# A change to a kernel

A Trainium2 kernel in raw Bass for eight cores. Each change is traced through the code before it is run; then its result is given, and at the end why.

## The inputs

From the reference program:

~~~python
D_MODEL = 2048
BATCH = 4
SEQ = 4096
DEPTH = 1
CONV_WIDTH = D_MODEL // 2
CONV_KERNEL = 31
ATTN_WIDTH = D_MODEL - CONV_WIDTH
N_HEADS = 16
HEAD_DIM = ATTN_WIDTH // N_HEADS
MIX_WIDTH = CONV_WIDTH + ATTN_WIDTH
DILATED_PATTERNS = ((128, 1), (512, 4), (2048, 16))
SPLITS = (CONV_WIDTH, CONV_WIDTH, CONV_WIDTH, ATTN_WIDTH, ATTN_WIDTH, ATTN_WIDTH, ATTN_WIDTH)
IN_WIDTH = sum(SPLITS)
SPLIT_POINTS = tuple(int(i) for i in np.cumsum(SPLITS)[:-1])
RMS_EPS = 1e-6
LN_EPS = 1e-5
MASK_VALUE = -1e30
def setup_inputs(seed: int = 0) -> dict:
    key = jax.random.key(seed)
    ks = jax.random.split(key, 13)
    f32 = jnp.float32
    nrm = lambda k, shape, scale: jax.random.normal(k, shape, f32) * scale
    return {
        "x": nrm(ks[0], (BATCH, SEQ, D_MODEL), 1.0),
        "norm_g": 1.0 + nrm(ks[1], (DEPTH, D_MODEL), 0.02),
        "w_in": nrm(ks[2], (DEPTH, D_MODEL, IN_WIDTH), D_MODEL ** -0.5),
        "conv_w": nrm(ks[3], (DEPTH, CONV_KERNEL, CONV_WIDTH), CONV_KERNEL ** -0.5),
        "conv_b": nrm(ks[4], (DEPTH, CONV_WIDTH), 0.01),
        "conv_norm_g": 1.0 + nrm(ks[5], (DEPTH, CONV_WIDTH), 0.02),
        "conv_norm_b": nrm(ks[6], (DEPTH, CONV_WIDTH), 0.01),
        "conv_pw_w": nrm(ks[7], (DEPTH, CONV_WIDTH, CONV_WIDTH), CONV_WIDTH ** -0.5),
        "conv_pw_b": nrm(ks[8], (DEPTH, CONV_WIDTH), 0.01),
        "q_norm_g": 1.0 + nrm(ks[9], (DEPTH, HEAD_DIM), 0.02),
        "k_norm_g": 1.0 + nrm(ks[10], (DEPTH, HEAD_DIM), 0.02),
        "w_out": nrm(ks[11], (DEPTH, MIX_WIDTH, D_MODEL), MIX_WIDTH ** -0.5),
    }
~~~

## The kernel

This version passes the check below. Parts that the changes do not touch are left out, as marked.

~~~python
import numpy as np
import ml_dtypes
from contextlib import ExitStack
import concourse.bass as bass
import concourse.mybir as mybir
from concourse.bass_utils import run_bass_kernel_spmd
F32 = mybir.dt.float32
BF16 = mybir.dt.bfloat16
ALU = mybir.AluOpType
AF = mybir.ActivationFunctionType
D = 2048
S = 4096
NB = 4
TPC = 2048
TB = 1024
IN_W = 7168
COL = dict(val=0, glu=1024, gate=2048, q=3072, k=4096, v=5120, bg=6144)
RMS_EPS = 1e-6
LN_EPS = 1e-5
SB_BASE = 16512
SB_END = 229344
NVT = 45
def by_place(ap):
    return ap.rearrange("p (r j) -> p r j", r=16)
def in_time(ap):
    return ap.rearrange("p (r j) -> p j r", r=16)
def by_time(ap):
    return ap.rearrange("p (j r) -> p r j", r=16)
def sl(start, count, step=1):
    return slice(start, start + (count - 1) * step + 1, step)
class Signal:
    def __init__(self, sem, step, known):
        self.sem, self.step, self.known = sem, step, known
        self.n, self.values = 0, {}
    def tick(self, *key):
        self.n += self.step
        self.values[key] = self.n
        return self.sem, self.step
    def at(self, *key):
        return self.sem, self.known.get(key, 1)
    def now(self):
        return self.sem, self.n
class Signals:
    def __init__(self, nc, es, known):
        self.nc, self.es, self.known, self.all = nc, es, known, {}
    def make(self, name, step=1):
        s = Signal(self.es.enter_context(self.nc.semaphore(name)), step, self.known.get(name, {}))
        self.all[name] = s
        return s
    def table(self):
        return {n: s.values for n, s in self.all.items()}
class Psum:
    def __init__(self, sg, known):
        self.full_sem = [sg.make(f"psum_full{u}").sem for u in range(12)]
        self.free_sem = [sg.make(f"psum_free{u}").sem for u in range(12)]
        self.before, self.place, self.known = [None] * 8, {}, known
        self.uses = [0] * 12
    def take(self, key, unit):
        banks = (unit,) if unit < 8 else (2 * unit - 16, 2 * unit - 15)
        held = {self.before[b] for b in banks if self.before[b]}
        self.uses[unit] += 1
        self.place[key] = (unit, self.uses[unit])
        for b in banks:
            self.before[b] = self.place[key]
        return [(self.free_sem[u], n) for u, n in sorted(held)]
    def unit(self, key):
        return (self.place.get(key) or self.known[key])[0]
    def filled(self, key):
        return self.full_sem[self.unit(key)], 1
    def freed(self, key):
        return self.free_sem[self.unit(key)], 1
    def full(self, key):
        unit, n = self.known.get(key, (8, 1))
        return self.full_sem[unit], n
    def done(self, key):
        unit, n = self.known.get(key, (8, 1))
        return self.free_sem[unit], n
class Mem:
    def __init__(self, nc):
        self.nc, self.n = nc, 0
    def at(self, name, shape, dt, off):
        self.n += 1
        size = int(np.prod(shape[1:])) * (2 if dt == BF16 else 4)
        end = off + (size + 31) // 32 * 32
        assert end <= SB_END, (name, end)
        return self.nc.alloc_sbuf_tensor_at(f"{name}_{self.n}", list(shape), dt, offset=off), end
def build_once(known, known_units):
    nc = bass.Bass("TRN2", target_bir_lowering=False)
    dt_in = lambda name, shape, dt=F32: nc.dram_tensor(name, list(shape), dt, kind="ExternalInput").ap()
# ... lines 90 to 104 left out
    out_d = nc.dram_tensor("out", [TPC, D], F32, kind="ExternalOutput").ap()
    kT_s = nc.dram_tensor("kT_s", [8, 128, 2 * TPC], BF16, kind="Internal").ap()
    v_s = nc.dram_tensor("v_s", [8, 2, 256, 8, 132], BF16, kind="Internal").ap()
    h_s = nc.dram_tensor("h_s", [128, 16, TB], BF16, kind="Internal").ap()
    u_s = nc.dram_tensor("u_s", [2, 4, 32, 4, 264], BF16, kind="Internal").ap()
    sw_s = nc.dram_tensor("sw_s", [2, 4, 32, 4, 256], BF16, kind="Internal").ap()
    d_s = nc.dram_tensor("d_s", [4, 1, TB], F32, kind="Internal").ap()
    es = ExitStack()
    sg = Signals(nc, es, known)
    P = Psum(sg, known_units)
    mem = Mem(nc)
    pos = SB_BASE
    def keep(name, shape, dt):
        nonlocal pos
        t, pos = mem.at(name, shape, dt, pos)
        return t
    hTA = keep("hT", [128, 16, TB], BF16)
    wbuf, wpw = [], []
    for i in range(3):
        wpw.append(mem.at(f"wbufpw{i}", [128, 8, 1024], BF16, pos)[0])
        wbuf.append(keep(f"wbuf{i}", [128, 16, 512], BF16))
    hTB = mem.at("hTB", [128, 16, TB], BF16, pos)[0]
    mixT = keep("mixT", [128, 16, TB], BF16)
    ident = keep("ident", [128, 128], BF16)
    onesbd = keep("onesbd", [128, 128], BF16)
# ... lines 130 to 136 left out
    u_tail = keep("u_tail", [128, 8, 4, 8], BF16)
    arena = pos
    wkv3 = mem.at("wkv3", [128, 16, 512], BF16, SB_END - 16384)[0]
    htail = mem.at("htail", [128, 16, 32], BF16, SB_END - 16384 - 1024)[0]
    wkv = wbuf + [wkv3]
    masks = mem.at("masks", [128, 4, 1024], BF16, SB_END - 8192)[0]
    def region(specs, start):
        out, p = {}, start
        for name, count, shape, dt in specs:
            ts = []
            for i in range(count):
                t, p = mem.at(name + (str(i) if count > 1 else ""), shape, dt, p)
                ts.append(t)
            out[name] = ts if count > 1 else ts[0]
        return out, p
    NORM_SPEC = [("xt", 3, [128, D], F32), ("xn", 2, [128, D], BF16), ("gbt", 1, [128, D], F32), ("ss", 2, [128, 1], F32),
                 ("rs", 2, [128, 1], F32)]
    KV_SPEC = [("vnat", 1, [128, 8, 8, 2, 66], BF16), ("ksq", 2, [128, TB], BF16), ("kln", 2, [128, TB], F32),
               ("kTo", 2, [128, TB], BF16)]
    kvb, p0 = region(KV_SPEC, arena)
    nb, p1 = region(NORM_SPEC, p0)
    assert p1 <= SB_END - 16384 - 1024
    cvy, py = region([("y", 1, [128, 32, 256], F32)], arena)
    y = cvy["y"]
    cvb, pc = region([("ybf", 2, [128, 4, 256], BF16), ("ysq", 2, [128, 4, 256], BF16), ("th", 1, [128, TB], F32),
                      ("ubf", 2, [128, 4, 264], BF16), ("us", 2, [128, 4, 264], BF16), ("wt", 2, [128, 144, 32], BF16)], py)
    lnb, pl = region([("mean", 1, [128, 256], F32),
                      ("tmp", 1, [128, 256], F32), ("rstd", 1, [128, 256], F32), ("swb", 2, [128, 4, 256], BF16),
                      ("swT", 1, [128, 8, TB], BF16)], py + 16384)
    qb, pq = region([("qsq", 2, [128, TB], BF16), ("qln", 1, [128, TB], F32)], pl)
    assert max(pc, pq) <= SB_END - 8192
    atb, pa = region([("bth", 1, [128, TB], F32), ("inv", 1, [128, TB], F32), ("den", 2, [128, 2, 8], F32),
                      ("rden", 2, [128, 2, 8], F32)], arena)
    otb, _ = region([("xr", 6, [128, 512], F32), ("ot", 4, [128, 512], F32)], pa)
    atb2, pa = region([("kTw", 2, [128, 3 * TB], BF16), ("vt", 2, [128, NVT, 132], BF16), ("pt", 6, [128, 1024], BF16),
                       ("acc", 4, [128, TB], F32), ("sgb", 2, [128, TB], BF16)], pa)
    atb.update(atb2)
    assert pa <= SB_END - 8192
    PP = [nc.alloc_psum_tensor(f"PP{i}", [128, 1024], F32) for i in range(4)]
    PPb = [t.bitcast(BF16) for t in PP]
    def bank(b):
        return PP[b // 2][:, (b % 2) * 512:(b % 2) * 512 + 512]
    def bank_bf(b):
        return PPb[b // 2][:, (b % 2) * 1024:(b % 2) * 1024 + 1024].rearrange("p (c t) -> p c t", c=8)
    def pair(key):
        return PP[P.unit(key) - 8]
    ident_in = sg.make("ident_in", 16)
    consts_in = sg.make("consts_in", 16)
    masks_in = sg.make("masks_in", 16)
    kv_w_in = [sg.make(f"kv_w_in{i}", 16) for i in range(4)]
    w_in_slot = [sg.make(f"w_in{i}", 16) for i in range(3)]
    x_in = [sg.make(f"x_in{i}", 16) for i in range(3)]
    gb_in = sg.make("gb_in", 16)
    s0_ss = sg.make("s0_ss")
# ... lines 191 to 228 left out
    inv_in = sg.make("inv_in", 16)
    scale_made = sg.make("scale_made")
    mixb_made = sg.make("mixb_made")
    xr_in = [sg.make(f"xr_in{i}", 16) for i in range(6)]
    ot_made = sg.make("ot_made")
# ... lines 234 to 239 left out
        loads += [("out", b, "out", i) for i in range(4)]
    order = {k: n for n, k in enumerate(loads)}
    def weight(stage, blk, kind, i=0):
        n = order[stage, blk, kind, i]
        return (wpw if kind == "pw" else wbuf)[n % 3], w_in_slot[n % 3].at(n), n
    ORDER = (0, 1, 3, 2)
    HOF = {0: hTB, 1: hTA, 3: hTB, 2: hTA}
    def norm_sp(e):
        for n in range(32):
            blk, tt = ORDER[n // 8], n % 8
            if n >= 3:
                e.wait_ge(*s0_xn.at(n - 3))
            for h in range(2):
                rows = sl(blk * TB + 2 * tt + h, 64, 16)
                e.dma_start(out=nb["xt"][n % 3][64 * h:64 * h + 64, :], in_=xe[rows, :]
                            ).then_inc(*(x_in[n % 3].tick(n) if h else x_in[n % 3].tick(n, 0)))
            if n == 0:
                e.dma_start(out=nb["gbt"][:], in_=gb).then_inc(*gb_in.tick())
            if n >= 2:
                yield
    def norm_act(e):
        for it in range(34):
            if it >= 2:
                n = it - 2
                blk, tt = ORDER[n // 8], n % 8
# ... lines 265 to 271 left out
            if it < 32:
                i = it % 2
                e.wait_ge(*x_in[it % 3].at(it))
                if it >= 2:
                    e.wait_ge(*P.full(("tr", it - 2, 1)))
# ... lines 277 to 307 left out
                e.wait_ge(*s0_xn.at(n))
                for half in range(2):
                    key = ("tr", n, half)
                    for s in P.take(key, 6 + half):
                        e.wait_ge(*s)
                    for c8 in range(8):
                        c = half * 8 + c8
                        m = e.transpose(out=bank_bf(6 + half)[:, c8, :], in_=nb["xn"][n % 2][:, c * 128:(c + 1) * 128],
                                        identity=ident[:])
                    m.then_inc(*P.filled(key))
            yield
    def norm_steps(bg, i, slot):
        if slot % 2 if 0 < i < 3 else i == 0 and slot % 2 == 0:
            next(bg, None)
    def first_steps(bg, cb, tt):
        if tt < 7 if cb == 0 else tt % 2:
            next(bg, None)
    def v_order(i):
        return [(cb, tt) for cb in range(2) for tt in range(8)] if i == 0 else [(cb, tt) for tt in range(8) for cb in range(2)]
    def kv_pe(e, i, bg):
        blk = ORDER[i]
        H = HOF[blk]
        if i == 0:
            for _ in range(3):
                next(bg)
        for n, (cb, tt) in enumerate(v_order(i)):
            e.wait_ge(*P.done(("tr", 8 * i + tt, 0)))
            e.wait_ge(*P.done(("tr", 8 * i + tt, 1)))
            if i == 0 and tt == 0:
                e.wait_ge(*kv_w_in[cb].at())
            key, b = ("v", blk, cb, tt), n % 6
            for s in P.take(key, b):
                e.wait_ge(*s)
            for c in range(16):
                m = e.matmul(bank(b), lhsT=H[:, c, tt * 128:(tt + 1) * 128], rhs=wkv[cb][:, c, :],
                             start=(c == 0), stop=(c == 15))
            m.then_inc(*P.filled(key))
            if i == 0:
                first_steps(bg, cb, tt)
            elif cb == 1:
                norm_steps(bg, i, tt)
        def proj(hp, half):
            key = ("k", blk, hp)
            if half == 0:
                if i == 0 and hp % 4 == 0:
                    e.wait_ge(*kv_w_in[2 + hp // 4].at())
                for s in P.take(key, 8 + hp % 2):
                    e.wait_ge(*s)
            for c in range(16):
                m = e.matmul(pair(key)[:, half * 512:half * 512 + 512], lhsT=wkv[2 + hp // 4][:, c, (hp % 4) * 128:(hp % 4) * 128 + 128],
                             rhs=H[:, c, half * 512:half * 512 + 512], start=(c == 0), stop=(c == 15))
            if half == 1:
                m.then_inc(*P.filled(key))
# ... lines 361 to 364 left out
        for hp in range(8):
# ... lines 366 to 378 left out
    def kv_act(e, i, bg):
        blk = ORDER[i]
        if i == 0:
            for _ in range(3):
                next(bg)
        for cb, tt in v_order(i):
            if i == 0:
                first_steps(bg, cb, tt)
            elif cb == 0:
                norm_steps(bg, i, tt)
            if cb == 0:
                if tt == 0 and i:
                    e.wait_ge(*v_stored.at(ORDER[i - 1]))
                key = ("v", blk, 0, tt)
# ... lines 393 to 395 left out
        for hp in range(8):
# ... lines 397 to 411 left out
    def kv_dve(e, i, bg):
        blk = ORDER[i]
        vnat = kvb["vnat"]
        ones_v = vnat[:].rearrange("p g t h e -> p (g t h) e")[:, :, 64:66]
        if i == 0:
            for _ in range(3):
                next(bg)
        for cb, tt in v_order(i):
            if i == 0:
                first_steps(bg, cb, tt)
            elif cb == 0:
                norm_steps(bg, i, tt)
            if cb == 1:
                if tt == 0 and i:
                    e.wait_ge(*v_stored.at(ORDER[i - 1]))
                if tt == 0 and i in (0, 2):
                    e.memset(ones_v, 1.0).then_inc(*(ones_set.tick(2) if i else ones_set.tick(0, 0)))
                if tt == 0 and i == 0:
                    e.wait_ge(*consts_in.at())
                    e.wait_ge(*ones_set.now())
# ... lines 432 to 437 left out
        for hp in range(8):
# ... lines 439 to 453 left out
    def kv_sp(e, i, bg):
        blk = ORDER[i]
        if i == 0:
            for _ in range(2):
                next(bg, None)
        for cb, tt in v_order(i):
            if i == 0:
                first_steps(bg, cb, tt)
            elif cb == 0:
                norm_steps(bg, i, tt)
            if i == 2 and cb == 0:
                for half in range(2):
                    e.wait_ge(*P.done(("tr", 23, half)))
                e.dma_start(out=h_s[:, 2 * tt:2 * tt + 2], in_=hTB[:, 2 * tt:2 * tt + 2]
                            ).then_inc(*(h_stored.tick() if tt == 7 else h_stored.tick(tt)))
        e.wait_ge(*ones_set.at(i // 2 * 2))
        for cb, tt in v_order(i):
            e.wait_ge(*P.done(("v", blk, cb, tt)))
        for h in range(2):
            e.dma_start(out=v_s[:, h, blk * 64:blk * 64 + 64].rearrange("g j t e -> j g (t e)"),
                        in_=kvb["vnat"][64 * h:64 * h + 64].rearrange("p g t h e -> p g (t h e)")
                        ).then_inc(*(v_stored.tick(blk) if h else v_stored.tick(blk, 0)))
        for hp in range(8):
            norm_steps(bg, i, 8 + hp)
            e.wait_ge(*P.done(("k", blk, hp)))
            e.dma_start(out=kT_s[hp, :, blk * TB:(blk + 1) * TB],
                        in_=kvb["kTo"][hp % 2][:]).then_inc(*k_stored[hp % 2].tick(blk, hp))
    def of_phase(ap, q):
        return ap.rearrange("p (s q j) -> p q j s", q=4, j=64)[:, q]
    def by_steps(ap):
        return ap.rearrange("p (j s) -> p s j", s=4)
    def conv_pe(e, blk):
        def proj(kind, c, u):
            wb, w_ok, n = weight("conv", blk, kind, c // 4)
            e.wait_ge(*w_ok)
            key = (kind, blk, c)
            for s in P.take(key, u):
                e.wait_ge(*s)
            for half in range(2):
                for ck in range(16):
                    m = e.matmul(pair(key)[:, half * 512:half * 512 + 512], lhsT=wb[:, ck, (c % 4) * 128:(c % 4) * 128 + 128],
                                 rhs=hTA[:, ck, half * 512:half * 512 + 512], start=(ck == 0), stop=(ck == 15))
            m.then_inc(*P.filled(key))
            w_last[n] = key
        def halo(wi):
            for kind, name, b in (("hv", "val", 4), ("hg", "glu", 5)):
                wb, w_ok, n = weight("conv", blk, name, wi)
                e.wait_ge(*w_ok)
                key = (kind, wi)
                for s in P.take(key, b):
                    e.wait_ge(*s)
                for j in range(4):
                    for ck in range(16):
                        m = e.matmul(bank(b)[:, 32 * j:32 * j + 32], lhsT=wb[:, ck, j * 128:(j + 1) * 128],
                                     rhs=htail[:, ck, :], start=(ck == 0), stop=(ck == 15))
                m.then_inc(*P.filled(key))
        def conv(c):
            key = ("cv", blk, c)
            for s in P.take(key, 10):
                e.wait_ge(*s)
            e.wait_ge(*u_in[c % 2].at(blk, c))
            e.wait_ge(*wt_made.at(blk, c))
            wt = cvb["wt"][c % 2][:].rearrange("k (x p) c -> k x (p c)", p=4)
            for g in range(4):
                for d in range(9):
                    m = e.matmul(pair(key)[:, 256 * g:256 * g + 256], lhsT=wt[:, 9 * g + d, :],
                                 rhs=cvb["us"][c % 2][:, g, 8 - d:264 - d], start=(d == 0), stop=(d == 8))
            m.then_inc(*P.filled(key))
        def stats(c):
            for kind, tile, ok, b in (("S", "ybf", ybf_made, 6), ("Q", "ysq", ysq_made, 7)):
# ... lines 524 to 527 left out
                for g in range(4):
                    m = e.matmul(bank(b)[:, 0:256], lhsT=onesq[:], rhs=cvb[tile][c % 2][:, g, :],
                                 start=(c == 0 and g == 0), stop=(c == 7 and g == 3))
                if c == 7:
                    m.then_inc(*P.filled((kind, blk)))
# ... lines 533 to 539 left out
        for c in range(8):
            if blk == 2 and c == 4:
                halo(1)
            proj("val", c, 8)
# ... lines 544 to 570 left out
    def conv_act(e, blk):
# ... lines 572 to 575 left out
        else:
            e.wait_ge(*mixb_made.at(2, 7, 1))
        def squares(c):
            e.wait_ge(*P.done(("cv", blk, c)))
            if c >= 2:
                e.wait_ge(*stat_added.at(blk, c - 2))
            e.copy(out=cvb["ybf"][c % 2][:], in_=y[:, 4 * c:4 * c + 4, :]).then_inc(*ybf_made.tick(blk, c))
            e.activation(out=cvb["ysq"][c % 2][:], in_=y[:, 4 * c:4 * c + 4, :], func=AF.Square).then_inc(*ysq_made.tick(blk, c))
        def gate(c):
            e.wait_ge(*P.full(("gate", blk, c)))
            e.activation(out=mixT[:, c, :], in_=pair(("gate", blk, c))[:], func=AF.Silu).then_inc(*P.freed(("gate", blk, c)))
        for c in range(8):
            if c:
                e.wait_ge(*u_made.at(blk, c - 1))
            if blk == 2 and c % 4 == 0:
                wi = c // 4
                e.wait_ge(*P.full(("hg", wi)))
# ... lines 593 to 621 left out
    def conv_dve(e, blk):
# ... lines 623 to 626 left out
        def tap_weights(c):
            if c >= 2:
                e.wait_ge(*P.full(("cv", blk, c - 2)))
            e.tensor_tensor(out=cvb["wt"][c % 2][:], in0=identq[:].unsqueeze(1).to_broadcast([128, 144, 32]),
                            in1=taps[:, c, :].unsqueeze(2).to_broadcast([128, 144, 32]), op=ALU.mult).then_inc(*wt_made.tick(blk, c))
        def taken(c):
            e.wait_ge(*P.full(("cv", blk, c)))
            e.tensor_tensor(out=y[:, 4 * c:4 * c + 4, :], in0=pair(("cv", blk, c))[:].rearrange("p (g j) -> p g j", g=4),
                            in1=vecq[:, 0, 4 * c:4 * c + 4].unsqueeze(2).to_broadcast([128, 4, 256]),
                            op=ALU.add).then_inc(*P.freed(("cv", blk, c)))
# ... lines 637 to 640 left out
        for c in range(8):
            ub = cvb["ubf"][c % 2]
            if blk == 2 and c % 4 == 0:
                wi = c // 4
                e.wait_ge(*P.done(("hg", wi)))
# ... lines 646 to 665 left out
            e.tensor_copy(out=u_tail[:, c], in_=ub[:, :, 256:264]).then_inc(*u_made.tick(blk, c))
            if c == 1 and blk == 3:
                for n in range(4):
                    e.wait_ge(*ot_out[n].at(2, 28 + n))
# ... lines 670 to 684 left out
        def each(ap):
            return ap[:].unsqueeze(1).to_broadcast([128, 4, 256])
        def scaled(c):
            yc = y[:, 4 * c:4 * c + 4, :]
            e.tensor_tensor(out=yc, in0=yc, in1=each(mean), op=ALU.subtract).then_inc(*y_centred.tick(blk, c))
            e.wait_ge(*y_centred.now())
            if c == 0:
                e.wait_ge(*rstd_made.at(blk))
            e.tensor_tensor(out=yc, in0=yc, in1=each(rstd), op=ALU.mult).then_inc(*y_scaled.tick(blk, c))
        for c in range(8):
            scaled(c)
    def pw_dve(e, blk):
        for c in range(8):
            e.wait_ge(*P.done(("gate", blk, c)))
        for co in range(8):
            key = ("pw", blk, co)
            e.wait_ge(*P.full(key))
            for q in range(4):
                out = mixT[:, co, :].rearrange("p (s q j) -> p q s j", q=4, j=64)[:, q]
                m = e.scalar_tensor_tensor(out=out, in0=by_steps(pair(key)[:, 256 * q:256 * q + 256]), scalar=pwb[:, co:co + 1],
                                           in1=out, op0=ALU.add, op1=ALU.mult)
            m.then_inc(*P.freed(key))
# ... lines 707 to 749 left out
        for hp in range(8):
# ... lines 751 to 762 left out
    def q_act(e, blk, hp):
        key, qn, i = ("q", blk, hp), ("qn", blk, hp), hp % 2
        e.wait_ge(*P.full(key))
        if hp >= 2:
            e.wait_ge(*P.full(("qn", blk, hp - 2)))
        e.activation(out=qb["qsq"][i][:], in_=pair(key)[:], func=AF.Square).then_inc(*qsq_made.tick(blk, hp))
        e.wait_ge(*P.full(qn))
        if hp:
            e.wait_ge(*P.done(("q", blk, hp - 1)))
        e.activation(out=qb["qln"][:], in_=pair(qn)[:], func=AF.Ln, bias=RMS_EPS, scale=1.0 / 64).then_inc(*P.freed(qn))
        e.wait_ge(*P.done(qn))
        e.activation(out=qb["qln"][:], in_=qb["qln"][:], func=AF.Exp, scale=-0.5).then_inc(*qexp_made.tick(blk, hp))
    def q_dve(e, blk, hp):
        key = ("q", blk, hp)
        e.wait_ge(*qexp_made.at(blk, hp))
        e.scalar_tensor_tensor(out=mixT[:, 8 + hp, :], in0=pair(key)[:], scalar=qkg[:, 0:1], in1=qb["qln"][:],
                               op0=ALU.mult, op1=ALU.mult).then_inc(*P.freed(key))
    NSTEP = 48
    LAG = 2
    def step_of(k):
        return k // 6, k % 6 // 3, (2, 1, 0)[k % 3]
    def queries(ap, c):
        return ap.rearrange("p (s c v j) -> p c s v j", s=4, c=2, v=2)[:, c]
    def sums(ap):
        return ap.rearrange("p (s v j) -> p s v j", s=4, v=2)
    def units(c, pat):
        every = slice(0, 4)
        if pat == 2:
            a = [(64 * (2 * s + v), 64, 4 * s + 2 * c + v, 16, 21 + 8 * v + 2 * s + c, slice(s, s + 1), slice(v, v + 1), slice(0, 64))
                 for s in range(4) for v in range(2)]
            two = [(4 * s + 2 * c + v, 4 * v + 2 * s + c, slice(s, s + 3, 2), slice(v, v + 1)) for s in range(2) for v in range(2)]
            return a + [(512 + 128 * n, 128, 2 * TB + r, 8, 37 + t, s, v, slice(0, 64))
                        for n, (r, t, s, v) in enumerate(two)]
        if pat == 1:
            return [(512 * v + col, n, 2 * TB + 2 * c + v + 512 * m, 4, 13 + 4 * m + 2 * v + c, every, slice(v, v + 1), j)
                    for v in range(2) for col, n, m, j in ((0, 128, -1, slice(0, 32)), (128, 256, 0, slice(0, 64)),
                                                           (384, 128, 1, slice(32, 64)))]
        both = slice(0, 2)
        ends = [(0, 64, 2 * TB - 128, 1, 0, every, both, slice(0, 8)), (64, 64, 2 * TB + 896, 1, 8, every, both, slice(56, 64))]
        return ends + [(128 + 128 * t, 128, 2 * TB + 128 * t, 1, t + 1, every, both, slice(8 * t, 8 * t + 16)) for t in range(7)]
    def attn_pe(e, blk):
        def scores(k):
# ... lines 805 to 814 left out
            for at in units(c, pat):
                col, n, k0, step, _, ss, vs, js = at
                for h in range(2):
                    hb = 64 * h
                    last[h] = e.matmul(pair(("s", blk, k, h))[:, col:col + n],
                                       lhsT=atb["kTw"][hp % 2][hb:hb + 64, sl(k0, 128, step)],
                                       rhs=queries(mixT[hb:hb + 64, 8 + hp, :], c)[:, ss, vs, js], start=True, stop=True)
            for h in range(2):
                last[h].then_inc(*P.filled(("s", blk, k, h)))
        def values(k):
            hp, c, pat = step_of(k)
            if k % 6 == 0:
                e.wait_ge(*vt_in[hp % 2].at(blk, hp))
            for h in range(2):
                key = ("o", blk, hp, h, c)
                if pat == 2:
                    for s in P.take(key, 4 + h):
                        e.wait_ge(*s)
                e.wait_ge(*mask_made.at(blk, k, h))
                todo = units(c, pat)
                for u, at in enumerate(todo):
                    col, n, _, _, tile, ss, vs, js = at
                    m = e.matmul(sums(bank(4 + h))[:, ss, vs, js],
                                 lhsT=atb["vt"][hp % 2][:, tile, 2 * h:2 * h + 128],
                                 rhs=atb["pt"][(2 * k + h) % 6][:, col:col + n],
                                 start=(pat == 2 and u == 0), stop=(pat == 0 and u == len(todo) - 1), skip_group_check=True)
                m.then_inc(*(P.filled(key) if pat == 0 else pv_made.tick(blk, k, h)))
        def gate(k):
# ... lines 843 to 851 left out
                m = e.matmul(bank(6 + half), lhsT=wb[:, c, (hp % 4) * 128:(hp % 4) * 128 + 128],
                             rhs=hTA[:, c, half * 512:half * 512 + 512], start=(c == 0), stop=(c == 15))
            if part % 3 == 2:
                m.then_inc(*P.filled(key))
                w_last[n] = key
        for k in range(NSTEP + LAG):
            if k < NSTEP:
                scores(k)
                gate(k)
            if k >= LAG:
                values(k - LAG)
    def acc_of(hp, h):
        return atb["acc"][hp % 2 * 2 + h]
    def half_of(ap, c):
        return ap.rearrange("p (s c x) -> p c s x", s=4, c=2)[:, c]
    def attn_act(e, blk):
        e.wait_ge(*P.done(("pw", blk, 6)))
        e.wait_ge(*P.done(("pw", blk, 7)))
        for k in range(NSTEP + LAG):
            for h in range(2):
                if k < NSTEP:
                    key = ("s", blk, k, h)
                    e.wait_ge(*P.full(key))
                    if k >= 3:
                        hp, c, pat = step_of(k - 3)
                        e.wait_ge(*(P.full(("o", blk, hp, h, c)) if pat == 0 else pv_made.at(blk, k - 3, h)))
                    e.activation(out=atb["pt"][(2 * k + h) % 6][:], in_=pair(key)[:], func=AF.Exp,
                                 scale=0.125).then_inc(*P.freed(key))
            if k >= LAG and (k - LAG) % 3 == 2:
                hp, c, _ = step_of(k - LAG)
                key = ("o", blk, hp, 0, c)
                if hp >= 2:
                    e.wait_ge(*mixb_made.at(blk, hp - 2, 0))
                e.wait_ge(*P.full(key))
                e.copy(out=half_of(acc_of(hp, 0)[:], c), in_=bank(4).rearrange("p (s x) -> p s x", s=4)).then_inc(*P.freed(key))
            if k % 3 == 0 and k:
                hp, half = (k - 3) // 6, (k - 3) % 6 // 3
                key = ("bg", blk, hp, half)
                e.wait_ge(*P.full(key))
                if hp:
                    e.wait_ge(*P.done(("bg", blk, hp - 1, half)))
                e.activation(out=atb["bth"][:, 512 * half:512 * half + 512], in_=bank(6 + half), func=AF.Tanh,
                             scale=0.5).then_inc(*gate_tanh.tick(blk, hp, half))
    def attn_dve(e, blk):
        if blk == 2:
            e.wait_ge(*masks_in.at())
        for k in range(NSTEP + LAG + 8):
            for h in range(2):
                if k < NSTEP:
                    _, c, pat = step_of(k)
                    p = atb["pt"][(2 * k + h) % 6]
                    e.wait_ge(*P.done(("s", blk, k, h)))
                    e.tensor_tensor(out=p[:], in0=p[:], in1=masks[:, (2 + c, 1, 0)[pat], :],
                                    op=ALU.mult).then_inc(*mask_made.tick(blk, k, h))
                if h == 0 and LAG <= k < NSTEP + LAG and (k - LAG) % 3 == 2:
                    hp, c, _ = step_of(k - LAG)
                    key = ("o", blk, hp, 1, c)
                    if hp >= 2:
                        e.wait_ge(*mixb_made.at(blk, hp - 2, 1))
                    e.wait_ge(*P.full(key))
                    e.tensor_copy(out=half_of(acc_of(hp, 1)[:], c),
                                  in_=bank(5).rearrange("p (s x) -> p s x", s=4)).then_inc(*P.freed(key))
            if k >= 9 and (k - 9) % 6 == 0 and (k - 9) // 6 < 8:
                hp = (k - 9) // 6
                e.wait_ge(*den_in.at(blk, hp))
                e.reciprocal(out=atb["rden"][hp % 2][:], in_=atb["den"][hp % 2][:]).then_inc(*rden_made.tick(blk, hp))
            if k >= 12 and k % 6 in (0, 2, 3):
                hp, inv = (k - 12) // 6, atb["inv"]
                if k % 6 == 0:
                    e.wait_ge(*inv_in.at(blk, hp))
                    e.scalar_tensor_tensor(out=inv[:], in0=atb["sgb"][hp % 2][:], scalar=0.5, in1=inv[:], op0=ALU.mult,
                                           op1=ALU.mult).then_inc(*scale_made.tick(blk, hp))
                else:
                    h = k % 6 - 2
                    rows = slice(64 * h, 64 * h + 64)
                    e.wait_ge(*scale_made.at(blk, hp))
                    e.tensor_tensor(out=mixT[rows, 8 + hp, :], in0=acc_of(hp, h)[rows, :], in1=inv[rows, :],
                                    op=ALU.mult).then_inc(*mixb_made.tick(blk, hp, h))
            if k % 3 == 0 and 3 <= k <= NSTEP:
                hp, half = (k - 3) // 6, (k - 3) % 6 // 3
                key, cs = ("bg", blk, hp, half), slice(512 * half, 512 * half + 512)
                e.wait_ge(*gate_tanh.at(blk, hp, half))
                e.scalar_tensor_tensor(out=atb["sgb"][hp % 2][:, cs], in0=atb["bth"][:, cs], scalar=1.0, in1=bank(6 + half),
                                       op0=ALU.add, op1=ALU.mult).then_inc(*P.freed(key))
    def attn_sp(e, blk):
        e0 = blk * TB
        lo = e0 - 2 * TB
        def load_k(hp):
            e.dma_start(out=atb["kTw"][hp % 2][:], in_=kT_s[hp, :, lo:e0 + TB]).then_inc(*k_in[hp % 2].tick(blk, hp))
        def rows_of(hp, first, count):
            return v_s[hp].rearrange("h j t e -> h (j t) e")[:, first // 2:(first + count) // 2, :]
        def load_v16(hp):
            vt, sig = atb["vt"][hp % 2], vt_in[hp % 2]
            e.dma_start(out=vt[:, 21:37].rearrange("p (h t) e -> p h (t e)", h=2),
                        in_=rows_of(hp, lo, 2 * TB).rearrange("h (p t) e -> p h (t e)", t=8)).then_inc(*sig.tick(blk, hp, 5))
            e.dma_start(out=vt[:, 37:45].rearrange("p (h t) e -> p h (t e)", h=2),
                        in_=rows_of(hp, e0, TB).rearrange("h (p t) e -> p h (t e)", t=4)).then_inc(*sig.tick(blk, hp, 6))
        def load_v4(hp):
            vt, sig = atb["vt"][hp % 2], vt_in[hp % 2]
            for h in range(2):
                e.dma_start(out=vt[:, 9:21].rearrange("p (m h t) e -> p h m (t e)", m=3, h=2)[:, h],
                            in_=rows_of(hp, e0 - 512, 1536)[h].rearrange("(m p t) e -> p m (t e)", m=3, t=2)
                            ).then_inc(*sig.tick(blk, hp, 1 + h))
        def load_v1(hp):
            vt, sig = atb["vt"][hp % 2], vt_in[hp % 2]
            for h in range(2):
                e.dma_start(out=vt[sl(h, 64, 2), 0:9], in_=rows_of(hp, e0 - 128, 1152)[h].rearrange("(t p) e -> p t e", p=64)
                            ).then_inc(*(sig.tick(blk, hp) if h else sig.tick(blk, hp, 0)))
# ... lines 960 to 966 left out
        for hp in range(2):
# ... lines 968 to 971 left out
        for hp in range(8):
            i = hp % 2
            if hp + 2 < 8:
                for h in range(2):
                    e.wait_ge(*pv_made.at(blk, 6 * hp + 3, h))
                load_v16(hp + 2)
                for h in range(2):
                    e.wait_ge(*P.full(("s", blk, 6 * hp + 5, h)))
                load_k(hp + 2)
                for h in range(2):
                    e.wait_ge(*pv_made.at(blk, 6 * hp + 4, h))
                load_v4(hp + 2)
            for h in range(2):
                e.wait_ge(*P.done(("o", blk, hp, h, 1)))
                row = 64 - h
                e.dma_start(out=atb["den"][i][:, h, :], in_=acc_of(hp, h)[row:row + 1, :].rearrange("o (p x) -> o p x", x=8)
                            ).then_inc(*(den_in.tick(blk, hp) if h else den_in.tick(blk, hp, 0)))
            if hp + 2 < 8:
                load_v1(hp + 2)
            e.wait_ge(*rden_made.at(blk, hp))
            e.dma_start(out=d_s[2 * i:2 * i + 2].rearrange("h o (p x) -> (o p) h x", x=8),
                        in_=atb["rden"][i][:]).then_inc(*den_out.tick(blk, hp))
            if hp:
                e.wait_ge(*mixb_made.at(blk, hp - 1, 1))
            e.wait_ge(*den_out.now())
            for h in range(2):
                e.dma_start(out=atb["inv"][64 * h:64 * h + 64, :], in_=d_s[2 * i + h].partition_broadcast(64)
                            ).then_inc(*(inv_in.tick(blk, hp) if h else inv_in.tick(blk, hp, 0)))
    def out_pe(e, blk):
        def tile(n, chunks):
            cb, tt = n // 8, n % 8
            wb, w_ok, wn = weight("out", blk, "out", cb)
            if tt == 0 and chunks[0] == 0:
                e.wait_ge(*w_ok)
            key, b = ("out", blk, n), n % 6
# ... lines 1007 to 1011 left out
            if chunks[-1] == 15:
                m.then_inc(*P.filled(key))
                w_last[wn] = key
        e.wait_ge(*mixb_made.at(blk, 5, 1))
        for n in range(6):
            tile(n, range(14))
        e.wait_ge(*mixb_made.at(blk, 6, 1))
        for n in range(6):
            tile(n, range(14, 15))
        e.wait_ge(*mixb_made.at(blk, 7, 1))
        for n in range(32):
            tile(n, range(15, 16) if n < 6 else range(16))
    def out_dve(e, blk):
        for n in range(32):
            key = ("out", blk, n)
            e.wait_ge(*xr_in[n % 6].at(blk, n))
            if n >= 4:
                e.wait_ge(*ot_out[n % 4].at(blk, n - 4))
            e.wait_ge(*P.full(key))
            e.tensor_tensor(out=otb["ot"][n % 4][:], in0=bank(n % 6), in1=otb["xr"][n % 6][:],
                            op=ALU.add).then_inc(*P.freed(key))
    def out_act(e, blk):
        for n in range(32):
            e.wait_ge(*P.done(("out", blk, n)))
            for h in range(2):
                rows = sl((blk - 2) * TB + 2 * (n % 8) + h, 64, 16)
                key = (blk, n) if h else (blk, n, 0)
                e.dma_start(out=out_d[rows, n // 8 * 512:n // 8 * 512 + 512],
                            in_=otb["ot"][n % 4][64 * h:64 * h + 64, :]).then_inc(*ot_out[n % 4].tick(*key))
    def out_sp(e, blk):
        for h in range(2):
            e.wait_ge(*P.full(("s", blk, 47, h)))
        for n in range(32):
            if n >= 6:
                e.wait_ge(*P.done(("out", blk, n - 6)))
            for h in range(2):
                rows = sl(blk * TB + 2 * (n % 8) + h, 64, 16)
                key = (blk, n) if h else (blk, n, 0)
                e.dma_start(out=otb["xr"][n % 6][64 * h:64 * h + 64, :],
                            in_=xe[rows, n // 8 * 512:n // 8 * 512 + 512]).then_inc(*xr_in[n % 6].tick(*key))
            if blk == 2 and n >= 8 and n % 2 == 0 and n < 24:
                if n == 8:
                    e.wait_ge(*P.full(("bg", 2, 7, 1)))
# ... lines 1055 to 1057 left out
    with es, nc.Block() as block:
        @block.tensor
        def _(e):
            e.wait_ge(*ident_in.at())
            norm = norm_pe(e)
            for i in range(4):
                kv_pe(e, i, norm)
            for blk in (2, 3):
                conv_pe(e, blk)
                q_pe(e, blk)
                pw_pe(e, blk)
                attn_pe(e, blk)
                out_pe(e, blk)
        @block.scalar
        def _(e):
            e.dma_start(out=ident[:], in_=ident_d).then_inc(*ident_in.tick())
            for n, (dst, src) in enumerate(((onesbd, onesbd_d), (onesq, onesq_d), (identq, identq_d),
                                            (vecq, vecq_d), (pwb, pwb_d), (qkg, qkg_d), (flag, flag_d))):
                e.dma_start(out=dst[:], in_=src).then_inc(*(consts_in.tick() if n == 6 else consts_in.tick(n)))
            norm = norm_act(e)
            for i in range(4):
                kv_act(e, i, norm)
            e.wait_ge(*consts_in.at())
            for blk in (2, 3):
                conv_act(e, blk)
                for hp in range(8):
                    q_act(e, blk, hp)
                attn_act(e, blk)
                out_act(e, blk)
        @block.vector
        def _(e):
            norm = norm_dve(e)
            for i in range(4):
                kv_dve(e, i, norm)
                if i == 0:
                    e.wait_ge(*consts_in.at())
                    e.wait_ge(*taps_in.at())
                    e.tensor_scalar(out=taps[:], in0=taps[:], scalar1=0.5, scalar2=None, op0=ALU.mult).then_inc(*taps_made.tick())
            for blk in (2, 3):
                conv_dve(e, blk)
                for hp in range(8):
                    q_dve(e, blk, hp)
                pw_dve(e, blk)
                attn_dve(e, blk)
                out_dve(e, blk)
        @block.gpsimd
        def _(e):
            for n, kind in enumerate(("v", "v", "k", "k")):
                if n:
                    e.wait_ge(*x_in[2 * n % 3].at(2 * n))
                first = COL[kind] + n % 2 * 512
                e.dma_start(out=wkv[n][:], in_=w_in[:, first:first + 512].rearrange("(c p) n -> p c n", p=128)
                            ).then_inc(*kv_w_in[n].tick())
            e.dma_start(out=taps[:], in_=taps_d).then_inc(*taps_in.tick())
            for n, (stage, blk, kind, i) in enumerate(loads):
                if n < 2:
                    e.wait_ge(*P.full(("v", 2, n, 7)))
                elif n == 2:
                    e.wait_ge(*P.full(("k", 2, 3)))
                else:
                    e.wait_ge(*P.full(w_last[n - 3]))
                if kind == "pw":
                    dst, src = wpw[n % 3], pw_d
                elif kind == "out":
                    dst, src = wbuf[n % 3], w_out[:, i * 512:i * 512 + 512]
                else:
                    dst, src = wbuf[n % 3], w_in[:, COL[kind] + i * 512:COL[kind] + i * 512 + 512]
                e.dma_start(out=dst[:], in_=src.rearrange("(c p) n -> p c n", p=128)).then_inc(*w_in_slot[n % 3].tick(n))
        @block.sync
        def _(e):
            norm = norm_sp(e)
            next(norm)
            for i in range(4):
                kv_sp(e, i, norm)
            for blk in (2, 3):
                conv_sp(e, blk)
                attn_sp(e, blk)
                out_sp(e, blk)
            for n in range(4):
                e.wait_ge(*ot_out[n].at(2, 28 + n))
                e.wait_ge(*ot_out[n].at(3, 28 + n))
    return nc, sg.table(), P.place
def build_program():
    _, known, units = build_once({}, {})
    return build_once(known, units)[0]
def _masks():
# ... lines 1144 to 1158 left out
    for c in range(2):
        places = np.array([4 * (u // 2) + 2 * c + u % 2 for u in range(8)])
        r8, j8 = np.repeat(places, 8)[None, :], np.tile(np.arange(8), 8)[None, :]
        r16, j16 = np.repeat(places, 16)[None, :], np.tile(np.arange(16), 8)[None, :]
# ... lines 1163 to 1167 left out
def _taps(w):
    a = np.zeros((4, 32, 8, 4, 9, 4), np.float32)
    wg = w.reshape(31, 8, 4, 32)
    for q in range(4):
        for d in range(9):
            for p in range(4):
                k = 30 - (4 * d + p - q)
                if 0 <= k <= 30:
                    a[q, :, :, :, d, p] = wg[k].transpose(2, 0, 1)
    return np.ascontiguousarray(a.reshape(128, 8, 144))
def _consts():
    bf = ml_dtypes.bfloat16
    onesbd = np.zeros((128, 128), np.float32)
    onesbd[:64, :64] = 1
    onesbd[64:, 64:] = 1
    return dict(masks=_masks().astype(bf), ident=np.eye(128, dtype=np.float32).astype(bf),
                onesbd=onesbd.astype(bf), onesq=np.kron(np.eye(4, dtype=np.float32), np.ones((32, 32), np.float32)).astype(bf),
                identq=np.tile(np.eye(32, dtype=np.float32), (4, 1)).astype(bf))
def kernel(x, norm_g, w_in, conv_w, conv_b, conv_norm_g, conv_norm_b, conv_pw_w, conv_pw_b,
# ... lines 1187 to 1189 left out
    cq = lambda v: np.tile(f(v)[0].reshape(32, 32).T, (4, 1))
    cm = lambda v: np.ascontiguousarray(f(v)[0].reshape(8, 128).T)
    shared = dict(
# ... lines 1193 to 1197 left out
        qkg=np.ascontiguousarray(np.stack([np.tile(f(q_norm_g)[0], 2), np.tile(f(k_norm_g)[0], 2)], axis=1)),
# ... lines 1199 to 1219 left out
~~~

## The check

Each version is built for the chip and then run in the instruction-level simulator with its race detector on. The run must end, and the outputs must be finite and agree with the reference within bounds. A version can fail by a data race, a semaphore race, a deadlock, NaN or inf, wrong values, a read of memory that it has not written, or a refusal by the build. The simulator fills memory that was never written with NaN and refuses most reads of bytes that still belong to an earlier tile.

## Change 1, to the kernel above

~~~diff
--- before.py
+++ after.py
@@ -165,11 +165,11 @@
                       ("swT", 1, [128, 8, TB], BF16)], py + 16384)
     qb, pq = region([("qsq", 2, [128, TB], BF16), ("qln", 1, [128, TB], F32)], pl)
     assert max(pc, pq) <= SB_END - 8192
-    atb, pa = region([("bth", 1, [128, TB], F32), ("inv", 1, [128, TB], F32), ("den", 2, [128, 2, 8], F32),
-                      ("rden", 2, [128, 2, 8], F32)], arena)
+    atb, pa = region([("bth", 1, [128, TB], F32), ("inv", 1, [128, TB], F32), ("den", 2, [64, 2, 16], F32),
+                      ("rden", 2, [64, 2, 16], F32)], arena)
     otb, _ = region([("xr", 6, [128, 512], F32), ("ot", 4, [128, 512], F32)], pa)
     atb2, pa = region([("kTw", 2, [128, 3 * TB], BF16), ("vt", 2, [128, NVT, 132], BF16), ("pt", 6, [128, 1024], BF16),
-                       ("acc", 4, [128, TB], F32), ("sgb", 2, [128, TB], BF16)], pa)
+                       ("acc", 6, [128, TB], F32), ("sgb", 2, [128, TB], BF16)], pa)
     atb.update(atb2)
     assert pa <= SB_END - 8192
     PP = [nc.alloc_psum_tensor(f"PP{i}", [128, 1024], F32) for i in range(4)]
@@ -249,6 +249,10 @@
             blk, tt = ORDER[n // 8], n % 8
             if n >= 3:
                 e.wait_ge(*s0_xn.at(n - 3))
+            if n == 2:
+                e.wait_ge(*kv_w_in[0].at())
+            if n == 8:
+                e.wait_ge(*kv_w_in[2].at())
             for h in range(2):
                 rows = sl(blk * TB + 2 * tt + h, 64, 16)
                 e.dma_start(out=nb["xt"][n % 3][64 * h:64 * h + 64, :], in_=xe[rows, :]
@@ -317,10 +321,10 @@
                     m.then_inc(*P.filled(key))
             yield
     def norm_steps(bg, i, slot):
-        if slot % 2 if 0 < i < 3 else i == 0 and slot % 2 == 0:
+        if slot % 2 if 0 < i < 3 else i == 0:
             next(bg, None)
     def first_steps(bg, cb, tt):
-        if tt < 7 if cb == 0 else tt % 2:
+        if tt < 6 if cb == 0 else tt == 7:
             next(bg, None)
     def v_order(i):
         return [(cb, tt) for cb in range(2) for tt in range(8)] if i == 0 else [(cb, tt) for tt in range(8) for cb in range(2)]
@@ -861,7 +865,7 @@
             if k >= LAG:
                 values(k - LAG)
     def acc_of(hp, h):
-        return atb["acc"][hp % 2 * 2 + h]
+        return atb["acc"][hp % 3 * 2 + h]
     def half_of(ap, c):
         return ap.rearrange("p (s c x) -> p c s x", s=4, c=2)[:, c]
     def attn_act(e, blk):
@@ -880,8 +884,8 @@
             if k >= LAG and (k - LAG) % 3 == 2:
                 hp, c, _ = step_of(k - LAG)
                 key = ("o", blk, hp, 0, c)
-                if hp >= 2:
-                    e.wait_ge(*mixb_made.at(blk, hp - 2, 0))
+                if hp >= 3:
+                    e.wait_ge(*mixb_made.at(blk, hp - 3, 0))
                 e.wait_ge(*P.full(key))
                 e.copy(out=half_of(acc_of(hp, 0)[:], c), in_=bank(4).rearrange("p (s x) -> p s x", s=4)).then_inc(*P.freed(key))
             if k % 3 == 0 and k:
@@ -895,7 +899,7 @@
     def attn_dve(e, blk):
         if blk == 2:
             e.wait_ge(*masks_in.at())
-        for k in range(NSTEP + LAG + 8):
+        for k in range(NSTEP + LAG + 10):
             for h in range(2):
                 if k < NSTEP:
                     _, c, pat = step_of(k)
@@ -906,23 +910,23 @@
                 if h == 0 and LAG <= k < NSTEP + LAG and (k - LAG) % 3 == 2:
                     hp, c, _ = step_of(k - LAG)
                     key = ("o", blk, hp, 1, c)
-                    if hp >= 2:
-                        e.wait_ge(*mixb_made.at(blk, hp - 2, 1))
+                    if hp >= 3:
+                        e.wait_ge(*mixb_made.at(blk, hp - 3, 1))
                     e.wait_ge(*P.full(key))
                     e.tensor_copy(out=half_of(acc_of(hp, 1)[:], c),
                                   in_=bank(5).rearrange("p (s x) -> p s x", s=4)).then_inc(*P.freed(key))
-            if k >= 9 and (k - 9) % 6 == 0 and (k - 9) // 6 < 8:
-                hp = (k - 9) // 6
+            if k >= 11 and (k - 11) % 6 == 0 and (k - 11) // 6 < 8:
+                hp = (k - 11) // 6
                 e.wait_ge(*den_in.at(blk, hp))
                 e.reciprocal(out=atb["rden"][hp % 2][:], in_=atb["den"][hp % 2][:]).then_inc(*rden_made.tick(blk, hp))
-            if k >= 12 and k % 6 in (0, 2, 3):
+            if k >= 12 and k % 6 >= 3:
                 hp, inv = (k - 12) // 6, atb["inv"]
-                if k % 6 == 0:
+                if k % 6 == 3:
                     e.wait_ge(*inv_in.at(blk, hp))
                     e.scalar_tensor_tensor(out=inv[:], in0=atb["sgb"][hp % 2][:], scalar=0.5, in1=inv[:], op0=ALU.mult,
                                            op1=ALU.mult).then_inc(*scale_made.tick(blk, hp))
                 else:
-                    h = k % 6 - 2
+                    h = k % 6 - 4
                     rows = slice(64 * h, 64 * h + 64)
                     e.wait_ge(*scale_made.at(blk, hp))
                     e.tensor_tensor(out=mixT[rows, 8 + hp, :], in0=acc_of(hp, h)[rows, :], in1=inv[rows, :],
@@ -984,12 +988,12 @@
             for h in range(2):
                 e.wait_ge(*P.done(("o", blk, hp, h, 1)))
                 row = 64 - h
-                e.dma_start(out=atb["den"][i][:, h, :], in_=acc_of(hp, h)[row:row + 1, :].rearrange("o (p x) -> o p x", x=8)
+                e.dma_start(out=atb["den"][i][:, h, :], in_=acc_of(hp, h)[row:row + 1, :].rearrange("o (p x) -> o p x", x=16)
                             ).then_inc(*(den_in.tick(blk, hp) if h else den_in.tick(blk, hp, 0)))
             if hp + 2 < 8:
                 load_v1(hp + 2)
             e.wait_ge(*rden_made.at(blk, hp))
-            e.dma_start(out=d_s[2 * i:2 * i + 2].rearrange("h o (p x) -> (o p) h x", x=8),
+            e.dma_start(out=d_s[2 * i:2 * i + 2].rearrange("h o (p x) -> (o p) h x", x=16),
                         in_=atb["rden"][i][:]).then_inc(*den_out.tick(blk, hp))
             if hp:
                 e.wait_ge(*mixb_made.at(blk, hp - 1, 1))
@@ -1103,8 +1107,8 @@
         @block.gpsimd
         def _(e):
             for n, kind in enumerate(("v", "v", "k", "k")):
-                if n:
-                    e.wait_ge(*x_in[2 * n % 3].at(2 * n))
+                if n == 1:
+                    e.wait_ge(*x_in[0].at(6))
                 first = COL[kind] + n % 2 * 512
                 e.dma_start(out=wkv[n][:], in_=w_in[:, first:first + 512].rearrange("(c p) n -> p c n", p=128)
                             ).then_inc(*kv_w_in[n].tick())
~~~

### Trace

1. The hunks in order.
 - Tiles: `den` and `rden` become [64, 2, 16] F32, and `acc` goes from 4 to 6 tiles.
 - `norm_sp`: at n == 2 it waits on `kv_w_in[0]`, at n == 8 on `kv_w_in[2]`.
 - `norm_steps`: for i == 0 every slot now steps, not only even ones.
 - `first_steps`: `tt < 7` becomes `tt < 6` in cb 0, and `tt % 2` becomes `tt == 7` in cb 1.
 - `acc_of`: index is hp % 3; the ACT and DVE copies into `acc` wait for `mixb_made` of hp-3.
 - `attn_dve`: NSTEP + LAG + 10 trips; reciprocal from k = 11; scale at k%6 = 3 and mixb at k%6 = 4, 5.
 - `attn_sp`: the rearranges of `den` and `d_s` use x=16.
 - gpsimd: only n == 1 waits, on `x_in[0].at(6)`.

2. Space. Does the arena still fit? Attention bytes from the arena: `bth` and `inv` 8192, four `den`/`rden` tiles at 128 bytes make 8704, `kTw` 20992, `vt` (11904 each) 44800, `pt` 57088, `acc` 81664, `sgb` 85760. The limit is 229344 - 8192 = 221152, so the arena must start at or below 135392. The printed part runs to 131712 after `onesbd`. The declarations of `onesq`, `identq`, `vecq`, `pwb`, `qkg`, `flag` and `taps` are left out. Their uses suggest 256 + 64 + 384 + 96 + taps, then `u_tail` 512. With BF16 taps (2304) the arena is 135328, which leaves 64 bytes. With F32 taps it is 137632. The passing assert for `p1` needs arena + 74368 <= 211936, so at most 137568, which rules out F32 taps beside a three-vector `vecq`. The sum therefore appears to fit by 64 bytes, but it rests on unprinted sizes.

3. Shapes of `den`. The row `acc_of(hp, h)[row:row + 1, :]` has 1024 values, now [1, 64, 16]; `den[i][:, h, :]` is [64, 16]. `d_s` rearranges to [64, 2, 16], equal to `rden[i]`. The same x is used both ways, so the order is restored.

4. `attn_dve` last trips. For hp = 7 the reciprocal is at k = 53, the scale at 57, mixb at 58 and 59; range(60) reaches them all. First trips: k = 11 reciprocal 0, k = 15 scale 0, k = 16 and 17 mixb 0.

5. Can SP and DVE lock in attention? SP iteration hp waits `rden_made` (DVE k = 6hp+11), then `mixb_made.at(blk, hp - 1, 1)`, which DVE also issues at k = 6hp+11, after the reciprocal. Then `inv` is loaded, and DVE needs it at 6hp+15. K and V for hp+2 were issued earlier in that iteration. No cycle is formed here.

6. Reuse of `acc`. The copy for hp at k = 6hp+4 waits mixb of hp-3, issued by DVE at k = 6hp-2 or 6hp-1. The wait comes later in DVE's own stream, so it can be met. Tiles 4 and 5 lie over `qsq` and `qln`; the O results that fill them follow DVE's masks, which follow `q_dve`.

7. Reuse of `sgb`. At k = 15 the scale for hp 0 reads `sgb[0]`, and later in the same trip the write for hp 2, half 0 goes to `sgb[0]`. Both are DVE instructions in order, read first, with only the `gate_tanh` wait between, which does not cover the scale. The Trainium skill's warning measures a stale read after a write; here it is a write after a read, and the next op normally starts once the pipe empties. This is a small residual risk.

8. New waits at the front. gpsimd n == 1 needs x_in for n = 6. SP issues n = 2 after `kv_w_in[0]`, which gpsimd issues unconditionally. SP n = 8 needs `kv_w_in[2]`, queued behind the wait for n = 6, which SP issued earlier. No cycle by these waits alone.

9. Step counts. Total for i = 0: before 7 + 4 + 4 = 15, now 6 + 1 + 8 = 15. With 3 initial steps and 8 each for i = 1 and 2, that is 34, matching `range(34)`. The total holds; the placement remains to be traced.

10. Placement on ACT. In `kv_act`, three `next(bg)` run it = 0, 1, 2. In `norm_act` the line `if it >= 2: n = it - 2` with `blk, tt = ORDER[n // 8], n % 8` handles the tile transposed as n; the body is partly left out, but the block and column are what a copy into `HOF` needs. So n = 0 is handled after the three initial steps. `first_steps` runs before the V work: at (0,0) it = 3, n = 1; at (0,1) n = 2; at (0,2) n = 3; at (0,3) n = 4; at (0,4) n = 5; at (0,5) it = 8, n = 6. At (0,6) and (0,7) the new condition `tt < 6` gives no step. The next step is at cb 1, tt 7, in the order of `v_order(0)`, which runs all of cb 0 first.

11. What PE needs. At (0,7) `kv_pe` does `e.wait_ge(*P.done(("tr", 8 * i + tt, 0)))` and the same for half 1, here ("tr", 7). The n = 7 evacuation belongs to it = 9, so ACT's tenth `next`. Before the change the call at (0,6) was exactly that tenth call, n = 7.

12. Can ACT reach (1,7) without PE? At (0,7) ACT has cb == 0 and sets `key = ("v", blk, 0, tt)`. The lines that use it are left out, but ACT evacuates this V tile and must have it filled. PE fills ("v", 0, 0, 7) only after `P.done` of ("tr", 7). PE waits for ACT, and ACT waits for PE.

13. Could another engine free tile 7? DVE may evacuate one half; its generator steps at the same (cb, tt) points. PE waits both halves, so one half on ACT suffices to block. PE's own next step is likewise only after (1,7), behind the blocked (0,7). SP and gpsimd issue no release of these banks.

14. Weighing. The attention re-timing and the new buffers close, apart from the tight space sum and the same-engine `sgb` order. The first fault met is in the first key/value block: the shortened `first_steps` leaves tile 7's evacuation behind V work that needs it, on every schedule. The reserve doubt is the unprinted evacuation body, whose index n = it - 2 is printed. The forecast is a hang in block 0, PE at V tile (0,7).

Verdict before the run: it deadlocks (chance of passing: 8 in 100).

### Result

The version deadlocked.

~~~text
DeadlockException: Deadlock detected!
simulate(): machine quiescent with 5 timeline(s) still parked — deadlock:
  Core 0: PE waits for ACT, ACT waits for PE.
  Core 0: PE is stuck at I-419 (EventSemaphore, just before kernel.py:346): psum_free6 (Sem118) is 7 and must be >= 8. ACT I-12455 (TensorCopy, kernel.py:275) would add 1, but comes 3 instructions after I-12452, where ACT is stuck; 42 more instructions would add to it.
  Core 0: ACT is stuck at I-12452 (EventSemaphore, just before kernel.py:398): psum_full1 (Sem101) is 1 and must be >= 2. PE I-437 (Matmult, kernel.py:346) would add 1, but comes 18 instructions after I-419, where PE is stuck; 22 more instructions would add to it.
  Core 0: SP is stuck at I-16016 (EventSemaphore, just before kernel.py:258): s0_xn (Sem141) is 8 and must be >= 9. DVE I-14327 (TensorScalarPtr, kernel.py:305) would add 1, but comes 17 instructions after I-14310, where DVE is stuck; 23 more instructions would add to it.
  Core 0: PL is stuck at I-15921 (EventSemaphore, just before kernel.py:1129): psum_full2 (Sem102) is 1 and must be >= 12. PE I-457 (Matmult, kernel.py:346) would add 1, but comes 38 instructions after I-419, where PE is stuck; 20 more instructions would add to it.
  Core 0: DVE is stuck at I-14310 (EventSemaphore, just before kernel.py:440): psum_full2 (Sem102) is 1 and must be >= 2. PE I-457 (Matmult, kernel.py:346) would add 1, but comes 38 instructions after I-419, where PE is stuck; 20 more instructions would add to it.
~~~

## Trying a fix

Steps 10 to 12 found this: PE's wait for `psum_free6` 8 is ("tr", 7) before V tile (0,7), and ACT's wait for `psum_full1` 2 is that V tile. The seventh step must return to column block 0; dropping the one at (1,7) keeps 15.

~~~diff
--- before.py
+++ after.py
@@ -325,5 +325,5 @@
             next(bg, None)
     def first_steps(bg, cb, tt):
-        if tt < 6 if cb == 0 else tt == 7:
+        if cb == 0 and tt < 7:
             next(bg, None)
     def v_order(i):
~~~

Ten steps now precede (0,7), as in the passing version, so tile 7 is evacuated first. Block 0 takes 7 + 0 + 8 = 15 steps, 34 in all. In the K slots SP issues x tile 12 + hp while ACT needs 10 + hp, so neither starves. The build passed, so the space doubt is gone. The remaining risks are the unprinted order inside the K loops and the attention hunks, not yet run, above all the `sgb` reuse. Chance of passing: 80 in 100.

The patched version failed with a data race.

~~~text
RaceCondition: Single-core race (core 0)
WRITE(sgb0_93_135) without proper synchronization with prior op READ(sgb0_93_135) which is DVE instruction #303, but this WRITE is only synchronized with DVE instructions through #297.
Prior Instruction I-14878 : DVE TensorScalarPtr out=[dt.float32@inv_62_104_set:[[1024, 128], [1, 1024]]] in=[dt.bfloat16@sgb0_93_135_set:[[1024, 128], [1, 1024]], 0.5, dt.float32@inv_62_104_set:[[1024, 128], [1, 1024]]] op0=AluOpType.mult reverse0=False op1=AluOpType.mult reverse1=False apply_transpose=False is_tensor_scalar_addr=False is_scalar_tensor_tensor=True is_tensor_tensor_scan=False negate_second_output=False  update:S[scale_made]++1
[cut]
~~~

### A second try, on top of the first

The run shows the deadlock gone, and a second fault of change 1 that it hid: the one step 7 of the trace called a small residual risk. The message, cut after the prior instruction, names a write of `sgb0` against the scale's read on DVE. The read is DVE #303, while the write is synchronized only through #297. Before the change the scale for hp ran at k = 6hp+12, and the first mixb, at 6hp+14, waited for `scale_made` ahead of the `sgb` write at 6hp+15. The move puts the scale into trip 6hp+15, just before that write for hp+2. Only the `gate_tanh` wait stands between, and it does not cover the scale. The write needs `scale_made` of hp-2. The wait keeps the new timing, whereas a third `sgb` tile would not fit in the 64 bytes that likely remain.

~~~diff
--- before.py
+++ after.py
@@ -935,4 +935,6 @@
                 hp, half = (k - 3) // 6, (k - 3) % 6 // 3
                 key, cs = ("bg", blk, hp, half), slice(512 * half, 512 * half + 512)
+                if hp >= 2:
+                    e.wait_ge(*scale_made.at(blk, hp - 2))
                 e.wait_ge(*gate_tanh.at(blk, hp, half))
                 e.scalar_tensor_tensor(out=atb["sgb"][hp % 2][:, cs], in0=atb["bth"][:, cs], scalar=1.0, in1=bank(6 + half),
~~~

For hp 2 to 7 the scale of hp-2 stands earlier in DVE's stream, at k = 6hp+3, the very trip of the half 0 write, so the wait is always met and orders both halves. `acc` reuse already waits for mixb of hp-3, and `acc` over `qln` is ordered through the scores on PE. The main risk is a further race in the unprinted loads of attention, whose tiles moved by 256 bytes. Chance of passing: 85 in 100.

The patched version passed the check.

The run confirms both repairs together; the patched version was not run on a chip. The waits on `scale_made` cure the race, each for a scale already issued, and leave the attention operations in the order in which the change put them. The first try gives up part of the front schedule: the step at (1, 7) is gone, so column block 1 of block 0 has none, while the step in every K slot stays. No run tested the `kv_w_in` waits or the `acc` hunk alone.

## Why change 1 failed

The first fault is a wait cycle. Each engine's stream is in order, and a wait blocks all behind it; this follows from the code and the message. In the passing kernel `tt < 7` put ACT's tenth `next` at (0, 6), before the V tile whose filling depended on it. The repair needs that line only.

These are real semaphore waits. The Trainium skill's page on debugging hangs names unsatisfiable waits as a cause, so a chip would hang too.

The second fault is a write after a read on one engine. The message shows that the detector does not take DVE's program order for it: an earlier op counts as finished only through a wait or an explicit drain. Before the change the mixb ops' own wait on `scale_made`, one trip ahead of the `sgb` write, gave that order unnoticed. What a chip would do without it was not tried; the stale data that the Trainium skill's VectorE page measures is of the other kind, a read after a write.

The trace in hindsight. The forecast of the deadlock was right, and steps 10 to 12 decided it.

Step 12 rested on left-out ACT lines, and the message confirms their wait. Step 13's "DVE may evacuate one half" was a guess; the message names ACT for `psum_free6`, the half 0 for which PE waits, and leaves half 1 open. Step 2's sum rested on unprinted sizes; a build that reaches the simulator settles that it fits.

Step 7 found the unguarded `sgb` overwrite but weighed it as a small residual risk. Once the deadlock was gone, the check refused the version for it.

To carry over. When a change moves the steps of an interleaved generator, compare for each consumer the number of `next` calls made before it with the number it needs; an unchanged total does not show that the order still works. When it moves an operation within one engine's stream, ask which wait used to stand between it and the next conflicting access of its tile: a write after its read, or any access after its write.
